# A change to a kernel

A Trainium2 kernel in Tile. Each change is traced through the code before it is run; then its result is given, and at the end why.

## The inputs

From the reference program:

~~~python
D_MODEL = 1024
BATCH = 1
SEQ = 2048
DEPTH = 1
ATTN_HEADS = 8
ATTN_KV_HEADS = 2
HEAD_DIM = 64
ATTN_GROUP = ATTN_HEADS // ATTN_KV_HEADS
ATTN_WIDTH = ATTN_HEADS * HEAD_DIM
KV_WIDTH = ATTN_KV_HEADS * HEAD_DIM
ROT_DIM = HEAD_DIM // 4
ROPE_THETA = 500000.0
IDX_HEADS = 4
IDX_DIM = 64
TOPK_MAX = 256
Q_BLOCK = 128
SSM_HEADS = 16
SSM_HEAD_DIM = 64
SSM_WIDTH = SSM_HEADS * SSM_HEAD_DIM
SSM_GROUPS = 4
SSM_HEADS_PER_GROUP = SSM_HEADS // SSM_GROUPS
SSM_STATE = 64
CONV_K = 4
CHUNK = 128
CONV_WIDTH = SSM_WIDTH + 2 * SSM_GROUPS * SSM_STATE
N_BRANCH = 2
EPS = 1e-6
SPLIT_SIZES = (ATTN_WIDTH, KV_WIDTH, KV_WIDTH, ATTN_WIDTH,
               IDX_HEADS * IDX_DIM, IDX_DIM, IDX_HEADS,
               SSM_WIDTH, SSM_WIDTH, SSM_GROUPS * SSM_STATE, SSM_GROUPS * SSM_STATE, SSM_HEADS,
               N_BRANCH * D_MODEL)
IN_WIDTH = sum(SPLIT_SIZES)
SPLIT_OFFSETS = tuple(int(o) for o in np.cumsum(SPLIT_SIZES)[:-1])
_drawn_inputs = setup_inputs
def setup_inputs(seed: int = 0) -> dict:
    key = jax.random.key(seed)
    ks = jax.random.split(key, 16)
    f32 = jnp.float32
    x = jax.random.normal(ks[0], (BATCH, SEQ, D_MODEL), f32)
    offset = jax.random.randint(ks[1], (BATCH, 1), 0, 4096, dtype=jnp.int32)
    positions = jnp.arange(SEQ, dtype=jnp.int32)[None, :] + offset
    norm_w = 1.0 + 0.02 * jax.random.normal(ks[2], (DEPTH, D_MODEL), f32)
    w_in = jax.random.normal(ks[3], (DEPTH, D_MODEL, IN_WIDTH), f32) * D_MODEL ** -0.5
    gate_bias = 0.01 * jax.random.normal(ks[4], (DEPTH, N_BRANCH * D_MODEL), f32)
    conv_w = jax.random.normal(ks[5], (DEPTH, CONV_K, CONV_WIDTH), f32) * CONV_K ** -0.5
    conv_b = 0.01 * jax.random.normal(ks[6], (DEPTH, CONV_WIDTH), f32)
    u = jax.random.uniform(ks[7], (DEPTH, SSM_HEADS), f32)
    dt0 = jnp.exp(u * (jnp.log(0.1) - jnp.log(0.001)) + jnp.log(0.001))
    dt_bias = dt0 + jnp.log(-jnp.expm1(-dt0))
    a_log = jnp.log(jax.random.uniform(ks[8], (DEPTH, SSM_HEADS), f32, 1.0, 16.0))
    d_skip = 1.0 + 0.1 * jax.random.normal(ks[9], (DEPTH, SSM_HEADS), f32)
    ssm_norm_w = 1.0 + 0.02 * jax.random.normal(ks[10], (DEPTH, SSM_WIDTH), f32)
    w_branch_a = jax.random.normal(ks[11], (DEPTH, ATTN_WIDTH, D_MODEL), f32) * ATTN_WIDTH ** -0.5
    w_branch_b = jax.random.normal(ks[12], (DEPTH, SSM_WIDTH, D_MODEL), f32) * SSM_WIDTH ** -0.5
    w_out = jax.random.normal(ks[13], (DEPTH, D_MODEL, D_MODEL), f32) * D_MODEL ** -0.5
    final_norm_w = 1.0 + 0.02 * jax.random.normal(ks[14], (D_MODEL,), f32)
    return {"x": x, "positions": positions, "norm_w": norm_w, "w_in": w_in, "gate_bias": gate_bias,
            "conv_w": conv_w, "conv_b": conv_b, "dt_bias": dt_bias, "a_log": a_log, "d_skip": d_skip,
            "ssm_norm_w": ssm_norm_w, "w_branch_a": w_branch_a, "w_branch_b": w_branch_b,
            "w_out": w_out, "final_norm_w": final_norm_w}
def setup_inputs(seed=0):
    import zlib
    import numpy as np
    out = dict(_drawn_inputs(seed))
    spreads = {}
    factors = {'norm_w': 3.604,
     'gate_bias': 27.472,
     'conv_b': 26.036,
     'ssm_norm_w': 94.564,
     'final_norm_w': 23.659,
     'd_skip': 27.241}
    for name, (base, spread) in spreads.items():
        noise = np.random.default_rng([zlib.crc32(name.encode()), seed]).standard_normal(out[name].shape)
        drawn = base * np.exp(spread * noise) if base else spread * noise
        out[name] = __import__('jax').numpy.asarray(drawn.astype(out[name].dtype))
    for name, factor in factors.items():
        out[name] = (out[name] * factor).astype(out[name].dtype)
    return out
~~~

## The kernel

This version passes the check below. Parts that the changes do not touch are left out, as marked.

~~~python
import math
from contextlib import ExitStack
import numpy as _np
import concourse.bass as bass
import concourse.tile as tile
from concourse import mybir
from concourse.masks import make_identity
FT = mybir.dt.float32
F16 = mybir.dt.float16
BF = mybir.dt.bfloat16
I32 = mybir.dt.int32
U8 = mybir.dt.uint8
I8 = mybir.dt.int8
AF = mybir.ActivationFunctionType
OP = mybir.AluOpType
AX = mybir.AxisListType
PSUM = bass.MemoryType.PSUM
DRAM = bass.MemoryType.DRAM
P = 128
S = 2048
D = 1024
NT = S // P
KC = D // P
H = 8
G = 2
HD = 64
IH = 4
NH = 16
# ... lines 29 to 32 left out
C_ZB, C_XB, C_BB, C_CB, C_DT, C_GT = 1604, 2628, 3652, 3908, 4164, 4180
TINY = 2.0 ** -126
BIG = 3.0e38
def MARK(label):
    pass
def _chain(*gens):
    for g in gens:
        yield from g
def _run_all(gen):
    while True:
        try:
            next(gen)
        except StopIteration as e:
            return e.value
def _take(gen, n):
    for _ in range(n):
# ... lines 49 to 62 left out
def _zip(a, b, na, nb):
    ia = ib = 0
    la = lb = True
    while la or lb:
        if la and (not lb or ia * nb <= ib * na):
            try:
                w = next(a)
                ia += 1
                yield w
            except StopIteration:
                la = False
        elif lb:
            try:
                w = next(b)
                ib += 1
                yield w
            except StopIteration:
                lb = False
def interleave(main, sides):
    total = max(1e-9, main[1])
    done, pos = 0.0, [0.0] * len(sides)
    for w in main[0]:
        done += w
        for k, (gen, ln) in enumerate(sides):
            while pos[k] is not None and pos[k] < ln * done / total:
                try:
                    pos[k] += next(gen)
                except StopIteration:
                    pos[k] = None
    for k, (gen, ln) in enumerate(sides):
        if pos[k] is not None:
            for _ in gen:
                pass
# ... lines 96 to 104 left out
XG = (0,), (1,), (2, 3)
SQE = "AVAA"
SPE = "PAAA"
TRE = "VA", "VA", "VA", "VA"
GB0 = 0
ORD = 'x0', 'p', 'b', 'x1', 'x2', 'x3', 'x'
# ... lines 111 to 131 stand in the diff
T_CNT = 4.5
F_FIN = 1.0
def hybrid_block(ctx, tc, a, out, dbg=None):
    nc = tc.nc
    V, A, PL, PE, SP = nc.vector, nc.scalar, nc.gpsimd, nc.tensor, nc.sync
    def pool(name, bufs, **kw):
        return ctx.enter_context(tc.tile_pool(name=name, bufs=bufs, **kw))
    x_d = a["x"][0]
    w_d = a["w_in"][0]
    cst = pool("cst", 1)
    dram = pool("dram", 1, space=DRAM)
    sm = pool("sm", 4)
    xctx = ExitStack()
    xp = xctx.enter_context(tc.tile_pool(name="xp", bufs=1))
    wpA = xctx.enter_context(tc.tile_pool(name="wpA", bufs=1))
    sctx = ExitStack()
    wsA = sctx.enter_context(tc.tile_pool(name="wsA", bufs=1))
    xsctx = ExitStack()
    xs = xsctx.enter_context(tc.tile_pool(name="xs", bufs=1))
    psc = ExitStack()
    psA = psc.enter_context(tc.tile_pool(name="psA", bufs=3, space=PSUM))
    psT = psc.enter_context(tc.tile_pool(name="psT", bufs=3, space=PSUM))
    psL = psc.enter_context(tc.tile_pool(name="psL", bufs=2, space=PSUM))
    def accps(shape, dt=FT):
        return psA.tile(shape, dt, name="acc", tag="acc")
    def trps(shape, dt=FT):
        return psT.tile(shape, dt, name="trp", tag="trp")
    def lgps0(shape, dt=FT):
        return psL.tile(shape, dt, name="lgp", tag="lgp")
    lgps = lgps0
    used = []
    wsc = cst.tile([P, 2 * 32], I32, name="wsc")
    wns = cst.tile([P, 32, KC], FT, name="wns")
    def pow2(f2, name):
        t = sm.tile([P, 1], I32, name=name + "t", tag="p2t")
        k = len(used)
        used.append(name)
# ... lines 169 to 183 left out
        for _ in range(3):
# ... lines 185 to 188 left out
    def weights_g(src, n, kc, name, stage, wp, wtag, junk=None):
# ... lines 190 to 198 left out
        ac = sm.tile([P, 1], FT, name=name + "a", tag="wac")
        A.activation(lo if junk is None else junk[0], st, AF.Square, accum_out=ac)
# ... lines 201 to 205 left out
        PE.matmul(pf, mxn, ac, start=True, stop=True)
# ... lines 207 to 246 left out
    id16 = cst.tile([P, P], F16, name="id16")
# ... lines 248 to 254 left out
    PL.affine_select(triu, triu, pattern=[[1, P]], compare_op=OP.is_ge, fill=0.0, base=0, channel_multiplier=-1)
# ... lines 256 to 267 left out
    mxs = mx[:, 1:2]
# ... lines 269 to 287 left out
        for _ in range(4):
# ... lines 289 to 301 left out
    def xstart():
# ... lines 303 to 305 left out
        def sq(k, o):
# ... lines 307 to 357 left out
        A.activation(th, xt, AF.Square, accum_out=ss)
        V.tensor_scalar(ss, ss, 2.0 ** -20 / D, EPS * 2.0 ** -20, OP.mult, OP.add)
        rs = rsqrt(ss, 1, "xr", p0)
        A.activation(th, xt, AF.Copy, scale=rs)
# ... lines 362 to 365 left out
    def proj(ps, i, hi, lo, first=True, last=True):
# ... lines 367 to 394 left out
    def dt_steps(b, pd):
# ... lines 396 to 413 left out
        A.activation(e, e, AF.Exp, scale=-1.0)
# ... lines 415 to 429 left out
        PE.matmul(pc, triu, fl(da), start=True, stop=True)
        V.tensor_copy(fl(acm[:, bs]), pc)
        pt_ = trps([P, N])
        PE.matmul(pt_, ones, fl(da), start=True, stop=True)
# ... lines 434 to 437 left out
        pv = pt_.rearrange("p (i j r) -> p i j r", j=NH // 2, r=2)
# ... lines 439 to 459 left out
    def conv(ps, m, cws, mi, cp, dst):
# ... lines 461 to 464 left out
        ac = cp.tile([P, 512], FT, name="cac", tag="cac")
# ... lines 466 to 471 left out
    def projT(ps, b, hi, lo, m, t0=0, t1=512):
# ... lines 473 to 490 left out
    X = {0}
    def load_i(c0, n, key, wp, tag, ws):
        MARK("ssdW")
        hi, lo, _, _ = yield from weights_g(w_d[:, c0:c0 + n], n, KC, key, ws, wp, tag)
        W[key] = hi, lo
    def load_dt(ws, wp):
        MARK("dt")
        hi, lo, _, inv = yield from weights_g(w_d[:, C_DT:C_DT + NH], NH, KC, "dt", ws, wp, "wd")
# ... lines 499 to 575 left out
        for hf in range(2):
# ... lines 577 to 579 left out
    def scan(u):
# ... lines 581 to 588 left out
        hs = slice(4 * g, 4 * g + 4)
# ... lines 590 to 639 left out
        def tail():
# ... lines 641 to 645 left out
            for k in range(4):
                MARK("ssdT")
                hl = sp.tile([P, 2, 256], F16, name="ohl")
# ... lines 649 to 682 left out
        while key not in W:
# ... lines 684 to 688 left out
    def idx_tiles(i0, i1, p1):
        for i in range(i0, i1):
# ... lines 691 to 698 left out
            hl = p1.tile([P, 6, 2, HD], F16, name="hl")
# ... lines 700 to 715 left out
    for k, _ in enumerate(xstart()):
# ... lines 717 to 719 left out
    if True:
        ra_ = dict(reuse_waits="tile")
        actx, cctx, ectx = ExitStack(), ExitStack(), ExitStack()
        sp = actx.enter_context(tc.tile_pool(name="sp", bufs=2, **ra_))
        xzp = actx.enter_context(tc.tile_pool(name="xzp", bufs=2, **ra_))
        bcp = actx.enter_context(tc.tile_pool(name="bcp", bufs=2, **ra_))
        cp = cctx.enter_context(tc.tile_pool(name="cp", bufs=2, **ra_))
        p0b = ectx.enter_context(tc.tile_pool(name="p0b", bufs=1, **ra_))
        pd = ectx.enter_context(tc.tile_pool(name="pd", bufs=1, **ra_))
        if True:
            xt_ = lambda *ts: _chain(*(xtile(i, p0b) for i in ts))
            wst = [_chain(load_z(0, wsA), load_x(1, wsA), load_z(1, wsA))]
            def x_stream():
                yield from xt_(4, 5)
                yield from dt_steps(0, pd)
                for b in range(1, 4):
                    yield from xt_(*range(max(6, 4 * b), 4 * b + 4))
                    X.add(b)
                    yield from dt_steps(b, pd)
            xst = x_stream()
            for u in range(-1, 15):
                tm = 20.6 if u % 2 == 0 else 30.8
                sides = []
                if u == -1:
                    sides.append((load_dt(pd, pd), 25))
                else:
                    while ("dt", u // 2 % 4) not in W:
                        next(xst, None)
                    sides.append((scan(u), 11))
                while (u + 1) // 2 % 4 not in X:
                    next(xst, None)
                if u == 9:
                    rope_tables(p0b.tile([P, D], FT, name="xt"))
                if u == 5:
                    wst[0] = _chain(load_bc(1, wsA), load_x(2, wsA), load_z(2, wsA), load_x(3, wsA), load_z(3, wsA))
                    next(wst[0], None)
                if u in (-1, 0, 6, 7, 8):
                    sides.append((_pace(wst[0], tm), tm))
                if u < 6:
                    sides.append((_pace(xst, tm), tm))
                if u == 14:
                    wst[0] = _chain(load_i(C_QI, 256, "iq", wpB, "w2", wsA), load_i(C_QI + 256, NI - 256, "ik", wpA, "w1", wsA))
                    sides.append((_pace(wst[0], tm), tm))
                    gz = projs(15)
                    interleave((_take(gz, 2), 10.2), sides)
# ... lines 765 to 767 left out
                    p1 = actx.enter_context(tc.tile_pool(name="p1a", bufs=2, **ra_))
                    interleave((_chain(gz, idx_tiles(0, NE, p1)), 10.4 + 3.4 * NE), [(scan_last(), SC15)])
                else:
                    interleave((gz if u == -1 else projs(u + 1), tm), sides)
        actx.close()
    psc.close()
    psA = psc.enter_context(tc.tile_pool(name="psA1", bufs=PA_, space=PSUM, reuse_waits="tile"))
    psT = psc.enter_context(tc.tile_pool(name="psT1", bufs=8 - PA_, space=PSUM, reuse_waits="tile"))
# ... lines 776 to 786 stand in the diff
    kk = kx.tile([P, 2, S], F16, name="kk")
    jkS = [kx.tile([P, KC, 256], I8, name="jkS")]
    for i in range(NE):
        load_k(i)
    MARK("topk")
    junkp = kx
    jkV = junkp.tile([P, S], U8, name="jkV")
    jkA = jkS[0].rearrange("p k n -> p (k n)")
    msk = dram.tile([NT, P, S], BF, name="msk")
    tie = junkp.tile([P, S], FT, name="tie")
    PL.iota(tie, pattern=[[1, S]], base=1, channel_multiplier=0, allow_small_or_imprecise_dtypes=True)
    V.tensor_scalar(tie, tie, -TINY, None, OP.mult)
# ... lines 799 to 812 stand in the diff
    cneg = cst.tile([P, 1], FT, name="cneg")
    V.memset(cneg, -(2.0 ** 60))
    nsel = cst.tile([P, NT], FT, name="nsel")
    V.memset(nsel, 0.0)
    bad = cst.tile([P, 1], I32, name="bad")
    qts = {}
    def load_q(i, lp):
        if i not in qts:
            qts[i] = lp.tile([P, IH, P], F16, name="qs", tag="qs")
            SP.dma_start_transpose(qts[i], hix[i, :, 0:IH * P])
        return qts[i]
    def scores(i, sc, lp, s1):
# ... lines 825 to 828 left out
        for c0 in range(0, n, 512):
            c1 = min(n, c0 + 512)
            for h in range(IH):
                ps = lgps([P, 512])
                PE.matmul(ps[:, :c1 - c0], qt[:, h], kk[:, 0, c0:c1], start=True, stop=False)
                PE.matmul(ps[:, :c1 - c0], qt[:, h], kk[:, 1, c0:c1], start=False, stop=True)
                r = lp.tile([P, 512], FT, name="r", tag="r")
                A.activation(r[:, :c1 - c0], ps[:, :c1 - c0], AF.Relu)
                V.scalar_tensor_tensor(sc[:, c0:c1], r[:, :c1 - c0], wix[:, i, h:h + 1],
                                       tie[:, c0:c1] if h == 0 else sc[:, c0:c1], OP.mult, OP.add,
                                       accum_out=s1[:, c0 // 512:c0 // 512 + 1] if h == IH - 1 else None)
# ... lines 840 to 844 left out
    nrm = cst.tile([P, 3], FT, name="nrm")
    od = dram.tile([P, 2, KC, D], F16, name="od")
    inv_o = []
    def early_weights():
# ... lines 849 to 853 left out
        for k, nm in enumerate(("w_branch_a", "w_branch_b", "w_out")):
# ... lines 855 to 863 left out
            ac = sm.tile([P, 1], FT, name=nm + "c", tag="wac")
# ... lines 865 to 874 left out
        for j in range(8):
# ... lines 876 to 878 left out
            hl = pre.tile([P, 2, KC, P], F16, name="phl", tag="phl")
# ... lines 880 to 885 left out
    def topk_group(tiles, scp, lp):
# ... lines 887 to 940 left out
        cnt, t1, t2, hf = st("cnt"), st("t1"), st("t2"), st("hf", 2)
        for ps_ in NPASS:
# ... lines 943 to 955 left out
                    V.tensor_scalar(t1, lo, TINY if ps_ == "P" else -2049 * TINY, None, OP.max)
# ... lines 957 to 970 left out
            V.tensor_tensor(MM[:, 1:6:2], bc_(cnt, 3), bc_(cg, 3), OP.is_ge)
            V.tensor_tensor(XX[:, 2:6], bc_(cf, 4), bc_(cnt, 4), OP.subtract)
            V.copy_predicated(SS, MM, XX)
            MMp = None if ps_ == "N" else MM
        V.reciprocal(cs, cs)
        cand = lp.tile([P, ng, 9], FT, name="cand", tag="cand")
        V.tensor_copy(cand[:, :, 0], hi[:, 0])
        for k, i in enumerate(tiles):
            n = (i + 1) * P
            V.scalar_tensor_tensor(ysc[:, :n], sct[i], hi[:, 0, k:k + 1], sct[i], OP.is_ge, OP.subtract, reverse1=True)
# ... lines 981 to 986 left out
        V.tensor_tensor(oh, kz[:, 2, None, 0:9].to_broadcast([P, ng, 9]), t1[:, 0, :, None].to_broadcast([P, ng, 9]), OP.is_equal)
        V.tensor_reduce(t2[:, 0], oh, axis=AX.X, op=OP.add)
        V.tensor_tensor(oh, oh, cand, OP.mult)
        V.tensor_reduce(t1[:, 0], oh, axis=AX.X, op=OP.add)
        V.tensor_scalar(t2, t2, 1e38, -1e38, OP.mult, OP.add)
        V.tensor_tensor(t1, t1, t2, OP.add)
        for k, i in enumerate(tiles):
            n = (i + 1) * P
            mk = ysc.bitcast(BF)[:, k % 3 * S:(k % 3 + 1) * S] if k % 3 < 2 else lp.tile([P, S], BF, name="mk", tag="mk", bufs=1)
            V.scalar_tensor_tensor(mk[:, :n], sct[i], t1[:, 0, k:k + 1], cneg.to_broadcast([P, n]), OP.is_lt, OP.mult,
                                   accum_out=nsel[:, i:i + 1])
            SP.dma_start(msk[i, :, :n], mk[:, :n])
            yield F_FIN * 1.1 * n / 960
            MARK("topk")
    def topk_stream():
        for lo_, hi_ in ((2, 9), (9, 13), (13, 16)):
            yield from topk_group(list(range(lo_, hi_)), scp, lp)
            yield 8.0
    MARK("sect")
    qd = dram.tile([NT, P, H * HD], FT, name="qd")
    zd = dram.tile([NT, P, H * HD], FT, name="zd")
# ... lines 1008 to 1015 stand in the diff
        nsec.append(name)
        return weights_g(w_d[:, c0:c0 + n], n, KC, name, wsA, wpA, f"w{1 - len(nsec) % 2}", jkS)
    class gates:
        def __init__(self, k):
            self.k = k
        def prep(self):
            k = self.k
            self.hi, self.lo, _, inv_g = yield from sect(C_GT + 256 * k, 256, f"gt{k}")
            self.gi = cst.tile([P, 1], FT, name=f"gi{k}")
            V.tensor_scalar(self.gi, inv_g, 2.0 ** -10, None, OP.mult)
            self.gb = (kv if k == 7 else ev).tile([P, 256], FT, name="gb", tag=f"gb{k // 7}")
            SP.dma_start(self.gb, a["gate_bias"][:, 256 * k:256 * k + 256].to_broadcast([P, 256]))
        def tile(self, i, ps):
            k = self.k
            t = ev.tile([P, 2, 256], FT, name="gt", bufs=GTB[0])
            V.scalar_tensor_tensor(t, ps, self.gi, self.gb[:, None, :].to_broadcast([P, 2, 256]), OP.mult, OP.add)
            A.activation(t, t, AF.Tanh, scale=0.5)
            SP.dma_start(gd[i:i + 2, :, 256 * k:256 * k + 256].rearrange("i p n -> p i n"), t)
    class silu_a:
        def __init__(self, k):
            self.k = k
        def prep(self):
            k = self.k
            self.hi, self.lo, _, inv = yield from sect(C_ZA + 256 * k, 256, f"za{k}")
            self.z = cst.tile([P, 1], FT, name=f"zi{k}")
            V.tensor_scalar(self.z, inv, 2.0 ** -11, None, OP.mult)
        def tile(self, i, ps):
            k = self.k
            t = ev.tile([P, 2, 256], FT, name="zt2", tag="gt", bufs=GTB[0])
            A.activation(t, ps, AF.Tanh, scale=self.z)
            V.scalar_tensor_tensor(t, t, 1.0, ps, OP.add, OP.mult)
            SP.dma_start(zd[i:i + 2, :, 256 * k:256 * k + 256].rearrange("i p n -> p i n"), t)
    class keys:
        def prep(self):
            self.hi, self.lo, _, self.inv = yield from sect(C_K, 256, "kv")
        def tile(self, i, ps):
            t = ev.tile([P, 2, 4, HD], FT, name="kvt", tag="gt", bufs=GTB[0])
# ... lines 1053 to 1065 stand in the diff
    class queries:
        def __init__(self, k):
            self.k = k
        def prep(self):
            k = self.k
            self.hi, self.lo, _, self.inv = yield from sect(C_Q + 256 * k, 256, f"q{k}")
        def tile(self, i, ps):
            k = self.k
            t = ev.tile([P, 2, 4, HD], FT, name="qt2", tag="gt", bufs=GTB[0])
            A.activation(t, ps.rearrange("p i (h d) -> p i h d", d=HD), AF.Copy, scale=2.0 ** -15)
            rope(t, 4, i, ev, 2)
            SP.dma_start(qd[i:i + 2, :, 256 * k:256 * k + 256].rearrange("i p n -> p i n"), t.rearrange("p i h d -> p i (h d)"))
    def project(secs, preps):
        for _ in preps[0]:
            pass
        for k, sec in enumerate(secs):
            nxt = preps[k + 1] if k + 1 < len(secs) else iter(())
            for i in range(0, NT, 2):
                MARK("sect")
                ps = accps([P, 2, 256])
                for h in range(2):
                    proj(ps[:, h], i + h, sec.hi, sec.lo, h == 0, h == 1)
                    if h == 1:
                        sec.tile(i, ps)
                    if i + h in ((SQ0, *range(PF0, PF0 + 10)) if k == 0 else range(10)):
                        next(nxt, None)
                    if i + h in ((13, 15) if k == 0 else (9, 13)) and k + 2 < len(secs):
# ... lines 1093 to 1098 stand in the diff
    secs = [gates(k) for k in range(7)] + zas + qs_ + [kvs, gates(7)]
    preps = [sec.prep() for sec in secs]
    for i, _ in enumerate(idx_tiles(NE, NT, p1)):
        for _ in range((1, 0, 1, 0, 2, 2, 2, 2, 0, 0)[i]):
            next(preps[0])
        if i == 9:
            next(preps[1])
    ictx.close()
    xsctx.close()
    ev = sctx.enter_context(tc.tile_pool(name="ev", bufs=1, reuse_waits="tile"))
    pre = kctx.enter_context(tc.tile_pool(name="pre", bufs=1, side="right"))
    scp = kctx.enter_context(tc.tile_pool(name="scp", bufs=1, side="right"))
    lp = kctx.enter_context(tc.tile_pool(name="lp", bufs=2, side="right"))
    ptk = project(secs, preps)
    for _ in _take(ptk, PRE):
        pass
    interleave((_take(ptk, NTK - PRE), (NTK - PRE) * 2.6), [(topk_stream(), TK), (early_weights(), 68)])
    ra = cst.tile([P, 1], FT, name="ra")
    io = cst.tile([P, 1], FT, name="io")
    kctx.close()
    wb = pool("wb", 1, side="right", reuse_waits="tile")
    wpa = [wb.tile([P, 4, D], F16, name=f"wpa{k}") for k in range(2)]
    wpb = [wb.tile([P, KC, D], F16, name=f"wpb{k}") for k in range(2)]
    def late_weights():
# ... lines 1123 to 1130 left out
        na, nb_ = wns[:, 30, :4], wns[:, 31, :KC]
        for k in range(2):
            V.tensor_scalar(na[:, 2 * k:2 * k + 2], zas[k].z.to_broadcast([P, 2]), s_a, None, OP.mult)
        V.tensor_scalar(nb_, snw, s_b, None, OP.mult)
        jobs = [(a["w_branch_b"][0], KC, nb_, wpb, q) for q in range(4)] + [(a["w_branch_a"][0], 4, na, wpa, q) for q in range(4)]
# ... lines 1136 to 1140 left out
        for k, (_, kc, ns, dst, q) in enumerate(jobs):
            st, cs_ = sts.pop(0), slice(256 * q, 256 * q + 256)
            if k == PNK:
                ne = sm.tile([P, NT], FT, name="ne")
                V.tensor_tensor(ne, nsel, kz[:, 3], OP.not_equal)
                nb = sm.tile([P, 1], FT, name="nb")
                V.tensor_reduce(nb, ne, axis=AX.X, op=OP.add)
                pn = trps([P, 1])
                PE.matmul(pn, ones, nb, start=True, stop=True)
                V.tensor_scalar(bad, pn, 0.5, None, OP.is_gt)
            for c in range(kc):
                PL.tensor_scalar(dst[0][:, c, cs_], st[:, c], ns[:, c:c + 1], 0.0, OP.mult, OP.add)
                V.scalar_tensor_tensor(dst[1][:, c, cs_], st[:, c], ns[:, c:c + 1], dst[0][:, c, cs_], OP.mult, OP.subtract)
                yield 1
            if k + 2 < len(jobs):
                sts.append(load(*jobs[k + 2]))
    with tc.tile_pool(name="wsF", bufs=2, side="right", reuse_waits="tile") as wsF:
        jkS[0] = wsF.tile([P, KC, 256], I8, name="jkS2", bufs=1)
# ... lines 1159 to 1173 stand in the diff
        return psF.tile(shape, FT, name="fi2", tag="fi2")
    def rowscale(f2, name, pool_):
        t = pool_.tile([P, 1], I32, name=name + "t", tag="rs1")
        s = pool_.tile([P, 1], I32, name=name + "s", tag=name + "s")
        v = pool_.tile([P, 1], I32, name=name + "v", tag=name + "v")
        V.tensor_scalar(t, f2.bitcast(I32), 24, None, OP.logical_shift_right)
# ... lines 1180 to 1184 left out
    def split_T(src, s, t, dst, nb, pe=False):
        A.activation(t[:, 0], src, AF.Copy, scale=s)
        n = nb * P // (2 if nb == KC else 1)
        for c in range(0, nb * P, n):
            V.scalar_tensor_tensor(t[:, 1, c:c + n], src[:, c:c + n], s, t[:, 0, c:c + n], OP.mult, OP.subtract)
# ... lines 1190 to 1193 left out
        m = KC // nb
        for hl in range(0, 2, m):
            pp = lgps2([P, m, nb, P], F16)
            for a in range(m):
                for k in range(nb):
                    PE.transpose(pp[:, a, k], t[:, hl + a, k * P:(k + 1) * P], id16)
# ... lines 1200 to 1300 stand in the diff
        va = ac.tile([P, 1], FT, name="va", bufs=NQ)
        V.tensor_copy(va, v_a)
        oT = ac.tile([P, 2, 4, P], F16, name="oT", bufs=NQ)
        yield
        yield from split_T(oaf, s_a, t, oT, 4, i == NT - 1)
# ... lines 1306 to 1351 stand in the diff
        MARK("finM")
        obt = fi.tile([P, 2, KC, P], F16, name="obt", bufs=1)
        SP.dma_start_transpose(obt.rearrange("p a k t -> p (a k) t"), obn[i].rearrange("t a d -> t (a d)"))
        mg = fi.tile([P, D], FT, name="mg", bufs=1)
        f2 = fi.tile([P, 2], FT, name="f2m")
        t = fi.tile([P, 2, D], F16, name="spm", bufs=1)
        for nh in range(2):
            cs_ = slice(512 * nh, 512 * nh + 512)
            gt = fi.tile([P, 2, 512], FT, name="gtl")
            SP.dma_start(gt, gd[i].rearrange("p (b n) -> p b n", b=2)[:, :, 512 * nh:512 * nh + 512])
            pa = fips([P, 512])
            for k in range(4):
                MARK("finM")
                PE.matmul(pa, oT[:, 0, k], wpa[0][:, k, cs_], start=(k == 0), stop=False)
                PE.matmul(pa, oT[:, 0, k], wpa[1][:, k, cs_], start=False, stop=False)
                PE.matmul(pa, oT[:, 1, k], wpa[0][:, k, cs_], start=False, stop=(k == 3))
                yield 0.64
            pb = fips([P, 512])
            for k in range(KC):
                MARK("finM")
                PE.matmul(pb, obt[:, 0, k], wpb[0][:, k, cs_], start=(k == 0), stop=False)
                PE.matmul(pb, obt[:, 0, k], wpb[1][:, k, cs_], start=False, stop=False)
                PE.matmul(pb, obt[:, 1, k], wpb[0][:, k, cs_], start=False, stop=(k == KC - 1))
                yield 0.64
            MARK("finM")
            f1 = fi.tile([P, 1], FT, name="f1")
# ... lines 1378 to 1381 left out
            A.activation(t[:, 1, cs_].bitcast(BF), mg[:, cs_], AF.Square, accum_out=f2[:, nh:nh + 1])
        V.tensor_tensor(f2[:, 0:1], f2[:, 0:1], f2[:, 1:2], OP.add)
        s_m, v_m = rowscale(f2[:, 0:1], "rm", fi)
        mT = fi.tile([P, 2, KC, P], F16, name="mT", bufs=1)
        yield from split_T(mg, s_m, t, mT, KC, i == NT - 1)
        st_[-1 - i] = (mT, v_m)
    def fin_O(i, fi):
        rows = slice(i * P, (i + 1) * P)
        mT, v_m = st_.pop(-1 - i)
        MARK("finO")
        xr = [fi.tile([P, 512], FT, name="xr", bufs=3) for _ in range(2)]
# ... lines 1393 to 1399 stand in the diff
            for k in range(KC):
                MARK("finO")
                PE.matmul(pq, mT[:, 0, k], wout[0][:, k, cs_], start=(k == 0), stop=False)
                PE.matmul(pq, mT[:, 0, k], wout[1][:, k, cs_], start=False, stop=False)
                PE.matmul(pq, mT[:, 1, k], wout[0][:, k, cs_], start=False, stop=(k == KC - 1))
                yield 0.64
            MARK("finO")
            f2 = fi.tile([P, 1], FT, name="f2")
            V.tensor_tensor(f2, v_m, io, OP.mult)
            V.scalar_tensor_tensor(xr[nh], pq, f2, xr[nh], OP.mult, OP.add)
            A.activation(sq, xr[nh], AF.Square, accum_out=s1[:, nh:nh + 1])
        V.tensor_scalar(s1[:, 0:1], s1[:, 0:1], s1[:, 1:2], None, OP.add)
        V.tensor_scalar(s1[:, 0:1], s1[:, 0:1], 1.0 / D, EPS, OP.mult, OP.add)
        rs = rsqrt(s1[:, 0:1], 1, "fr", fi)
        for nh in range(2):
            cs_ = slice(512 * nh, 512 * nh + 512)
# ... lines 1416 to 1423 stand in the diff
            for k in range(2):
                SP.dma_start(wout[k][:, c], od[:, k, c])
                yield
        SP.dma_start(fnw, a["final_norm_w"].rearrange("(o d) -> o d", o=1).to_broadcast([P, D]))
    def last(i):
        if i == NT - 1:
            flush()
        return
        yield
    def fin_stream(first):
        for i in range(NT):
            o = fin_O(i - 1, fi) if i else iter(())
            while i not in oTs:
                yield None
            if i == NT - 1:
                yield from _take(o, 8)
            mg_ = fin_M(i, fi)
            if i == 0:
                lw = load_out() if first else iter(())
                for w in mg_:
                    yield w
                    next(lw, None)
            elif i < NT - 1:
                yield from _take(mg_, MO)
                yield from _zip(mg_, o, ZM, 16)
            else:
                yield from mg_
                yield from o
        yield from fin_O(NT - 1, fi)
    GTB[0] = 4
    sctx.close()
# ... lines 1455 to 1495 stand in the diff
    def exact_topk(gp):
        nonlocal kk, tie, lgps
        lgps = lgps2
        kk = gp.tile([P, 2, S], F16, name="kk2", bufs=1)
        tie = gp.tile([P, S], FT, name="tie2", bufs=1)
        for i in range(NT):
            load_k(i)
        PL.iota(tie, pattern=[[1, S]], base=1, channel_multiplier=0, allow_small_or_imprecise_dtypes=True)
        V.tensor_scalar(tie, tie, -TINY, None, OP.mult)
        left = gp.tile([P, S], FT, name="left", bufs=1)
        PL.iota(left, pattern=[[-1, S]], base=S, channel_multiplier=0, allow_small_or_imprecise_dtypes=True)
        qts.clear()
        for i in range(2, NT):
            n = (i + 1) * P
            x = gp.tile([P, S], FT, name="xsc", tag="xsc", bufs=1)
            y = gp.tile([P, S], FT, name="ysc2", tag="ysc2", bufs=1)
            jk = gp.tile([P, S], U8, name="jk2", tag="jk2", bufs=1)
            s1 = gp.tile([P, 4], FT, name="s12", tag="s12")
            _run_all(scores(i, x, gp, s1))
# ... lines 1515 to 1519 left out
            for b in range(31, -1, -1):
# ... lines 1521 to 1523 left out
                V.tensor_scalar(jk[:, :n], x[:, :n], thr.bitcast(FT), 0.0, OP.is_ge, OP.add, accum_out=cnt)
                V.tensor_scalar(ge, cnt, 256.0, None, OP.is_ge)
# ... lines 1526 to 1531 left out
            V.tensor_scalar(jk[:, :n], x[:, :n], T, 0.0, OP.is_gt, OP.add, accum_out=cnt)
# ... lines 1533 to 1535 left out
            for b in range(11, -1, -1):
                V.tensor_scalar(t, t, 2.0 ** b, None, OP.add)
                V.tensor_scalar(jk[:, :n], y[:, :n], t, 0.0, OP.is_ge, OP.add, accum_out=cnt)
# ... lines 1539 to 1541 left out
            mk = gp.tile([P, S], BF, name="mk2", tag="mk2", bufs=1)
            V.scalar_tensor_tensor(mk[:, :n], x[:, :n], T, y[:, :n], OP.is_le, OP.mult)
            SP.dma_start(msk[i, :, :n], mk[:, :n])
    with tc.If(nc.values_load(bad[0:1, 0:1], min_val=0, max_val=1) > 0):
        with tc.tile_pool(name="gp", bufs=2) as gp:
# ... lines 1547 to 1550 left out
def _rank():
    from statistics import NormalDist
    n = _np.arange(1, S + 1)
# ... lines 1554 to 1556 left out
    c = _np.broadcast_to(_np.stack([k, -(2.0 ** 60) * _np.maximum((k + 1) * P - TOPK, 0)]), (P, 2, NT))
    return _np.ascontiguousarray(_np.concatenate([r, c], 1), dtype=_np.float32)
CONSTS = {"rank": _rank}
_INS = ["x", "positions", "norm_w", "w_in", "gate_bias", "conv_w", "conv_b", "dt_bias", "a_log", "d_skip",
        "ssm_norm_w", "w_branch_a", "w_branch_b", "w_out", "final_norm_w"]
# ... lines 1562 to 1568 stand in the diff
        arrays["in_" + name] = v
        aps[name] = nc.dram_tensor("in_" + name, v.shape, mybir.dt.from_np(v.dtype), kind="ExternalInput").ap()
    for name, f in CONSTS.items():
        v = f()
        arrays["in_" + name] = v
        aps[name] = nc.dram_tensor("in_" + name, v.shape, FT, kind="ExternalInput").ap()
    o = nc.dram_tensor("out_x", (S, D), FT, kind="ExternalOutput").ap()
# ... lines 1576 to 1579 left out
    return r.results[0]["out_x"].reshape(1, S, D)
~~~

## The check

Each version is built for the chip and then run in the instruction-level simulator with its race detector on. The run must end, and the outputs must be finite and agree with the reference within bounds. A version can fail by a data race, a semaphore race, a deadlock, NaN or inf, wrong values, a read of memory that it has not written, or a refusal by the build. The simulator fills memory that was never written with NaN and refuses most reads of bytes that still belong to an earlier tile. Tile gives a tile its slot at its first write; tiles of one tag take their slots in the order in which the code first writes them, while other ready work may be reordered; a deadlock over slots is found when the kernel is built. The race detector takes semaphore waits and drains, with what follows from them, as order. Queue order serves between TensorE's matmuls and transposes, except in the row-tile case below; on another engine it does not order a compute instruction's write after an earlier compute instruction's read, whatever the distance. It also counts as data races, when nothing orders them, two engines on one PSUM bank and 32-partition quadrant, reads included; two matmuls from different row tiles of one tiling mode into one bank and quadrant; and two Pool instructions in which different Q7 cores both read or both write the same 16 partitions, the cores being counted from each operand's start partition. A wait on an engine's compute instruction covers its earlier compute instructions. Most reads of SBUF or PSUM bytes last written under another tensor's name are refused, padding included.

## Change 1, to the kernel above

~~~diff
--- before.py
+++ after.py
@@ -111,21 +111,16 @@
 EK = 4
 PRE2 = 8
 PNK = 3
-PLD = 2
 SQ0 = 5
 PF0 = 6
 NA = 2
-LAG = 3
-PB = 3
+LAG = 2
+CH = 1024
+XB = 3
+TB = 4
 SPY = 2.0
-QY = 0.3
-PHA = 4
-PL_ = 2
-PQ_ = 2
-PM = 0
-XO = 0
+PL_ = 4
 PA_ = 6
-A_F = 1.2
 XT = 2.0, 8.0
 DVE0 = 1000.0
 T_OPS = 1.5
@@ -776,11 +771,6 @@
     lgps = accps
     MARK("idx")
     kv = pool("kv", 1, side="right", reuse_waits="tile")
-    lnb = kv.tile([P, 1], FT, name="lnb")
-    V.memset(lnb, 8 * math.log(2.0))
-    q2t = [kv.tile([P, H, P], F16, name="q2t")]
-    for t in q2t:
-        V.memset(t, 0.0)
     kctx = ExitStack()
     kx = kctx.enter_context(tc.tile_pool(name="kx", bufs=1, side="right", reuse_waits="tile"))
     p1 = ictx.enter_context(tc.tile_pool(name="p1", bufs=2, reuse_waits="tile"))
@@ -799,14 +789,9 @@
     cbias = cst.tile([P, P], FT, name="cbias")
     V.memset(cbias, 0.0)
     PL.affine_select(cbias, cbias, pattern=[[-1, P]], compare_op=OP.is_ge, fill=-BIG, base=0, channel_multiplier=1)
-    cmask = cst.tile([P, P], BF, name="cmask")
+    cmask = cst.tile([P, 2 * P], BF, name="cmask")
     V.memset(cmask, 0.0)
-    PL.affine_select(cmask, cmask, pattern=[[-1, P]], compare_op=OP.is_ge, fill=-(2.0 ** 60), base=0, channel_multiplier=1)
-    idb = cst.tile([P, P], BF, name="idb")
-    V.tensor_copy(idb, id16)
-    cmaskT = cst.tile([P, 1, P], BF, name="cmaskT")
-    V.memset(cmaskT, 0.0)
-    PL.affine_select(cmaskT[:, 0], cmaskT[:, 0], pattern=[[1, P]], compare_op=OP.is_ge, fill=-(2.0 ** 60), base=0, channel_multiplier=-1)
+    PL.affine_select(cmask[:, P:], cmask[:, P:], pattern=[[-1, P]], compare_op=OP.is_ge, fill=-(2.0 ** 60), base=0, channel_multiplier=1)
     ysc = junkp.tile([P, S], FT, name="ysc")
     kz = cst.tile([P, 4, NT], FT, name="kz")
     SP.dma_start(kz, a["rank"])
@@ -1008,8 +993,7 @@
     gd = dram.tile([NT, P, 2 * D], FT, name="gd")
     KK = kv.tile([P, G, 2, S], F16, name="KK")
     KHt, K2t = ([KK[:, g, j] for g in range(G)] for j in range(2))
-    Vt = kv.tile([P, NT, G, 130], F16, name="Vt")
-    V.memset(Vt, 1.0)
+    Vt = kv.tile([P, NT, G, 2 * HD], F16, name="Vt")
     nsec = []
     GTB = [3]
     def sect(c0, n, name):
@@ -1053,13 +1037,12 @@
             A.activation(t, ps.rearrange("p i (h d) -> p i h d", d=HD), AF.Copy, scale=2.0 ** -15)
             rope(t[:, :, 0:2], 2, i, ev, 2)
             ks = ev.tile([P, 2, G, 2, P], F16, name="kst", tag="gt", bufs=GTB[0])
-            PL.memset(ks[:, :, :, 1, 66:128], 0.0)
-            PL.memset(ks[:, :, :, 1, 64:66], 2.0 ** 15)
             for hf in range(2):
                 V.tensor_copy(ks[:, :, :, 0, hf * 64:hf * 64 + 64], t[:, :, 0:2])
-            V.tensor_tensor(ks[:, :, :, 1, 0:64], t[:, :, 0:2], ks[:, :, :, 0, 0:64], OP.subtract)
+            for hf in range(2):
+                V.tensor_tensor(ks[:, :, :, 1, hf * 64:hf * 64 + 64], t[:, :, 0:2], ks[:, :, :, 0, 0:64], OP.subtract)
             V.tensor_copy(Vt[:, i:i + 2, :, 0:64], t[:, :, 2:4])
-            V.tensor_tensor(Vt[:, i:i + 2, :, 65:129], t[:, :, 2:4], Vt[:, i:i + 2, :, 0:64], OP.subtract)
+            V.tensor_tensor(Vt[:, i:i + 2, :, 64:128], t[:, :, 2:4], Vt[:, i:i + 2, :, 0:64], OP.subtract)
             for k in range(2):
                 SP.dma_start_transpose(KK[:, :, :, (i + k) * P:(i + k + 1) * P].rearrange("p g j t -> p (g j) t"),
                                        ks[:, k].rearrange("p g j n -> p (g j n)"))
@@ -1093,6 +1076,7 @@
                         next(preps[k + 2])
                     yield 2.6
     qsc = [cst.tile([P, 1], FT, name=f"qsc{k}") for k in range(2)]
+    nqsc = [cst.tile([P, 1], FT, name=f"nqsc{k}") for k in range(2)]
     kvs = keys()
     qs_ = [queries(k) for k in range(2)]
     zas = [silu_a(k) for k in range(2)]
@@ -1159,15 +1143,15 @@
         interleave((_take(ptk, 192 - EK - NTK), (192 - EK - NTK) * 2.6), [(late_weights(), 48)])
     for k in range(2):
         V.tensor_scalar(qsc[k], qs_[k].inv, kvs.inv, HD ** -0.5 * 2.0 ** 10, OP.mult, OP.mult)
+        V.tensor_scalar(nqsc[k], qsc[k], -1.0, None, OP.mult)
     V.tensor_scalar(ra, ra, kvs.inv, None, OP.mult)
     MARK("wfin")
     psc.close()
     psL = pool("psL2", PL_, space=PSUM, reuse_waits="tile")
-    psQ = pool("psQ", PQ_, space=PSUM, reuse_waits="tile") if PQ_ else psL
     psO = pool("psO", 2, space=PSUM, reuse_waits="tile")
-    psA = psc.enter_context(tc.tile_pool(name="psS", bufs=6 - PL_ - PQ_, space=PSUM, reuse_waits="tile"))
+    psA = psc.enter_context(tc.tile_pool(name="psS", bufs=6 - PL_, space=PSUM, reuse_waits="tile"))
     fi = at = pw = None
-    lag = 1
+    wide = 2 * P
     def lgps2(shape, dt=FT):
         return psL.tile(shape, dt, name="lg2", tag="lg2")
     def fips(shape):
@@ -1200,101 +1184,88 @@
             A.copy(dst[:, hl:hl + m], pp)
             yield KC * 0.056
     NQ = 3
-    st_, oTs, mts = {}, {}, {}
-    def load_mt(i):
-        mts[i] = at.tile([P, NT, P], BF, name="mkt")
-        SP.dma_start_transpose(mts[i][:, 0:i + 1], msk[i, :, 0:(i + 1) * P])
-    def att_A(i):
+    st_, oTs, mks, Qs, pend, tails = {}, {}, {}, {}, [], []
+    LNB = 8 * math.log(2.0)
+    def load_mk(i):
+        mks[i] = at.tile([P, wide if wide < S else S], BF, name="mka")
+        SP.dma_start(mks[i][:, :(i + 1) * P], msk[i, :, :(i + 1) * P])
+    def prep_q(i):
         MARK("attA")
-        n = (i + 1) * P
-        nck = (n + 511) // 512
-        q32 = at.tile([P, H, HD], FT, name="q32")
+        q32 = at.tile([P, H, HD], FT, name="q32", bufs=1)
         SP.dma_start(q32.rearrange("p h d -> p (h d)"), qd[i])
-        mk = None
-        if i >= 2:
-            mk = at.tile([P, n if lag == 1 else S], BF, name="mka", bufs=1)
-            SP.dma_start(mk[:, :n], msk[i, :, :n])
-            if lag > 1:
-                load_mt(i)
         yield 1.0
         MARK("attA")
-        q1 = at.tile([P, H, 2, HD], F16, name="q1", bufs=1)
-        q2 = q2t[0]
+        while tails:
+            _run_all(tails.pop(0))
+        q1 = at.tile([P, H, 2, HD], F16, name="q1", tag="spa", bufs=1)
         V.tensor_copy(q1[:, :, 0], q32)
         V.tensor_tensor(q1[:, :, 1], q32, q1[:, :, 0], OP.subtract)
-        A.copy(q2[:, :, 0:64], q1[:, :, 0])
-        yield 0.5
-        MARK("attA")
-        Q1 = ac.tile([P, H, P], F16, name="Q1", bufs=2)
-        SP.dma_start_transpose(Q1, q1.rearrange("p h a d -> p (h a d)"))
-        yield QY
-        mxs_ = at.tile([P, H, 4], FT, name="mxs")
-        for h in range(H):
-            for c in range(nck):
-                MARK("attA")
-                c0, c1 = c * 512, min(n, c * 512 + 512)
-                ps = psQ.tile([P, 512], FT, name="lq", tag="lq" if PQ_ else "lg2")
-                PE.matmul(ps[:, :c1 - c0], Q1[:, h], KHt[h // 4][:, c0:c1], start=True, stop=True)
-                jk = pw.tile([P, 512], BF, name="jk", tag="jk", bufs=1)
-                if i >= 2:
-                    V.tensor_tensor_reduce(jk[:, :c1 - c0], ps[:, :c1 - c0], mk[:, c0:c1], 1.0, -BIG, OP.add, OP.max, mxs_[:, h, c:c + 1])
-                else:
-                    if i == 1:
-                        V.tensor_reduce(mxs_[:, h, 1:2], ps[:, 0:P], axis=AX.X, op=OP.max)
-                    V.tensor_tensor_reduce(jk[:, :P], ps[:, n - P:n], cmask, 1.0, -BIG, OP.add, OP.max, mxs_[:, h, 0:1])
-                yield (c1 - c0) / 2400
-        MARK("attA")
-        rm = at.tile([P, H], FT, name="rm")
-        V.tensor_reduce(rm, mxs_[:, :, :(2 if i == 1 else nck)], axis=AX.X, op=OP.max)
-        V.tensor_scalar(rm, rm, -(2.0 ** -15), None, OP.mult)
-        V.tensor_copy(q2[:, :, 64], rm)
-        V.tensor_tensor(q2[:, :, 65], rm, q2[:, :, 64], OP.subtract)
-        yield 0.5
-        MARK("attA")
-        Q2 = ac.tile([P, H, P], F16, name="Q2", bufs=2)
-        SP.dma_start_transpose(Q2, q2.rearrange("p h n -> p (h n)"))
-        st_[i] = (Q1, Q2)
-        yield 0.5
-    pend, plo, tails = [], [], []
-    def pv():
-        MARK("attB")
-        if len(plo) >= (PLD if lag > 1 else 1):
-            pv_lo()
-        i, g, j, ph, pl, B = pend.pop(0)
-        if j == 0:
-            B["po"] = [psO.tile([P, 2, 256], FT, name="po", tag="po") for _ in range(2)]
-        for h in range(4):
-            PE.matmul(B["po"][h // 2][:, h % 2, 0:129], ph[:, h], Vt[:, j, g, 0:129], start=(j == 0 and h % 2 == 0), stop=False)
-        plo.append((i, g, j, pl, B))
-        while j == i and plo:
-            pv_lo()
-    def pv_lo():
-        i, g, j, pl, B = plo.pop(0)
-        po, oa = B["po"], B["oa"]
-        for h in range(4):
-            PE.matmul(po[h // 2][:, h % 2, 0:65], pl[:, h], Vt[:, j, g, 0:65], start=False, stop=(j == i and h % 2 == 1))
-        if j == i:
+        Qs[i] = ac.tile([P, H, P], F16, name="Q1", bufs=2)
+        SP.dma_start_transpose(Qs[i], q1.rearrange("p h a d -> p (h a d)"))
+        yield 2.0
+    def weights_h(i, h, B):
+        n = (i + 1) * P
+        g = h // 4
+        xm = pw.tile([P, wide], FT, name="xm", bufs=XB if wide == S else 2)
+        mxs_ = at.tile([P, 4], FT, name="mxs", bufs=4)
+        c = 0
+        for c0 in range(0, n, 512):
+            MARK("attL")
+            c, c1 = c0 // 512, min(n, c0 + 512)
+            ps = lgps2([P, 512])
+            PE.matmul(ps[:, :c1 - c0], Qs[i][:, h], KHt[g][:, c0:c1], start=True, stop=False)
+            PE.matmul(ps[:, :c1 - c0], Qs[i][:, h], K2t[g][:, c0:c1], start=False, stop=True)
+            mk = mks[i][:, c0:c1] if i >= 2 else cmask[:, 2 * P - n:]
+            V.tensor_tensor_reduce(xm[:, c0:c1], ps[:, :c1 - c0], mk, 1.0, mxs_[:, c - 1:c] if c else -BIG, OP.add, OP.max, mxs_[:, c:c + 1])
+            yield (c1 - c0) * 0.85e-3
+        yield None
+        MARK("attL")
+        nb = at.tile([P, 1], FT, name="nb", bufs=4)
+        V.tensor_scalar(nb, mxs_[:, c:c + 1], nqsc[g], LNB, OP.mult, OP.add)
+        A.activation(xm[:, :n], xm[:, :n], AF.Exp, bias=nb, scale=qsc[g], accum_out=B["den"][:, h:h + 1])
+        parts = []
+        for k0 in range(0, n, CH):
+            w = min(CH, n - k0)
+            hl = pw.tile([P, 2 * min(CH, wide)], F16, name="hl", bufs=2)
+            A.copy(hl[:, :w], xm[:, k0:k0 + w])
+            PL.tensor_tensor(hl[:, w:2 * w], xm[:, k0:k0 + w], hl[:, :w], OP.subtract)
+            pT = pw.tile([P, 2 * min(CH, wide) // P, P], F16, name="pT", bufs=TB)
+            SP.dma_start_transpose(pT[:, :2 * w // P], hl[:, :2 * w])
+            parts.append((k0 // P, w // P, pT))
+        pend.append((i, h, parts, B))
+    def values_h():
+        i, h, parts, B = pend.pop(0)
+        g, r = h // 4, h % 4
+        if r == 0:
+            B["po"] = psO.tile([P, 4, P], FT, name="po", tag="po")
+        po = B["po"]
+        for j0, nb_, pT in parts:
+            for b in range(nb_):
+                MARK("attV")
+                j = j0 + b
+                PE.matmul(po[:, r], pT[:, b], Vt[:, j, g], start=(r == 0 and j == 0), stop=False)
+                PE.matmul(po[:, r, 0:HD], pT[:, nb_ + b], Vt[:, j, g, 0:HD], start=False, stop=(r == 3 and j == i))
+                if b % 4 == 3 or b == nb_ - 1:
+                    yield (b % 4 + 1) * 0.086
+        if r == 3:
+            if g == 0:
+                while tails:
+                    _run_all(tails.pop(0))
+                B["oa"] = at.tile([P, H, HD], FT, name="oa", bufs=1)
+            MARK("attV")
             rc = at.tile([P, 4], FT, name="rc")
-            for b in range(2):
-                pob = po[b]
-                oag = oa[:, 4 * g + 2 * b:4 * g + 2 * b + 2]
-                rcb = rc[:, 2 * b:2 * b + 2]
-                V.reciprocal(rcb, pob[:, :, 64])
-                if XO == 2:
-                    for h in range(2):
-                        A.activation(oag[:, h], pob[:, h, 0:64], AF.Copy, scale=rcb[:, h:h + 1])
-                        V.scalar_tensor_tensor(oag[:, h], pob[:, h, 65:129], rcb[:, h:h + 1], oag[:, h], OP.mult, OP.add)
-                else:
-                    V.tensor_copy(oag, pob[:, :, 0:64])
-                    V.tensor_tensor(oag, oag, pob[:, :, 65:129], OP.add)
-                    (V if XO else PL).tensor_tensor(oag, oag, rcb[:, :, None].to_broadcast([P, 2, HD]), OP.mult)
+            oag = B["oa"][:, 4 * g:4 * g + 4]
+            V.reciprocal(rc, B["den"][:, 4 * g:4 * g + 4])
+            A.copy(oag, po[:, :, 0:HD])
+            V.tensor_tensor(oag, oag, po[:, :, HD:2 * HD], OP.add)
+            PL.tensor_tensor(oag, oag, rc[:, :, None].to_broadcast([P, 4, HD]), OP.mult)
             if g == G - 1:
                 tails.append(tail(i, B))
     def tail(i, B):
-        MARK("attB")
+        MARK("attT")
         oaf = B["oa"].rearrange("p h d -> p (h d)")
         V.tensor_tensor(oaf, oaf, B["za"].rearrange("p h d -> p (h d)"), OP.mult)
-        t = at.tile([P, 2, H * HD], F16, name="spa", bufs=1)
+        t = at.tile([P, 2, H * HD], F16, name="spa", tag="spa", bufs=1)
         f2 = at.tile([P, 1], FT, name="f2a")
         A.activation(t[:, 1].bitcast(BF), oaf, AF.Square, accum_out=f2)
         s_a, v_a = rowscale(f2, "ra", at)
@@ -1306,46 +1277,22 @@
         oTs[i] = (oT, va)
     def flush():
         while pend:
-            pv()
+            _run_all(values_h())
         while tails:
             _run_all(tails.pop(0))
-    def att_B(i):
-        Q1, Q2 = st_.pop(i)
-        mt = mts.pop(i, None)
-        MARK("attB")
-        B = {"za": at.tile([P, H, HD], FT, name="za"), "oa": at.tile([P, H, HD], FT, name="oa", bufs=1)}
+    def att(i):
+        B = {"den": at.tile([P, H], FT, name="den", bufs=2), "za": at.tile([P, H, HD], FT, name="za")}
         SP.dma_start(B["za"].rearrange("p h d -> p (h d)"), zd[i])
-        for g in range(G):
-            for j in range(i + 1):
-                MARK("attB")
-                js = slice(j * P, (j + 1) * P)
-                hs = slice(4 * g, 4 * g + 4)
-                ps = lgps2([P, 4, P])
-                masked = i >= 2 or j == i
-                PE.matmul(ps, KHt[g][:, js], Q1[:, hs], start=True, stop=False)
-                onP = masked and j % 8 < PM
-                PE.matmul(ps, K2t[g][:, js], Q2[:, hs], start=False, stop=not onP)
-                p32 = pw.tile([P, 4, P], FT, name="p32", bufs=PB if lag > 1 else 2)
-                if masked:
-                    mb = (mt[:, j:j + 1] if i >= 2 else cmaskT).to_broadcast([P, 4, P])
-                    if onP:
-                        PE.matmul(ps, idb, mb, start=False, stop=True)
-                    else:
-                        V.tensor_tensor(p32, ps, mb, OP.add)
-                A.activation(p32, p32 if masked and not onP else ps, AF.Exp, bias=lnb, scale=qsc[g])
-                ph = pw.tile([P, 4, P], F16, name="ph", bufs=lag + 1 if lag > 1 else 2)
-                pl = pw.tile([P, 4, P], F16, name="pl", bufs=lag + 1 + PLD if lag > 1 else 3)
-                if j % 4 < PHA:
-                    A.copy(ph, p32)
-                else:
-                    PL.tensor_scalar(ph, p32, 1.0, 0.0, OP.mult, OP.add)
-                PL.tensor_tensor(pl, p32, ph, OP.subtract)
-                pend.append((i, g, j, ph, pl, B))
-                if len(pend) > lag:
-                    pv()
+        n = i + 1
+        for h in range(H):
+            v = values_h() if len(pend) >= (LAG if wide == S else 1) else iter(())
+            ws = weights_h(i, h, B)
+            for w in _zip(iter(lambda: next(ws), None), v, (n + 3) // 4, (n + 3) // 4):
                 if tails and next(tails[0], True) is True:
                     tails.pop(0)
-                yield 1.0
+                yield w
+            for _ in ws:
+                pass
     def fin_M(i, fi):
         rows = slice(i * P, (i + 1) * P)
         oT, v_a = oTs.pop(i)
@@ -1393,7 +1340,7 @@
         for nh in range(2):
             SP.dma_start(xr[nh], x_d[rows, 512 * nh:512 * nh + 512])
         s1 = fi.tile([P, 2], FT, name="s1")
-        sq = fi.tile([P, 512], BF, name="sq", bufs=1)
+        sq = fi.tile([P, 512], I8, name="sq", bufs=1)
         for nh in range(2):
             cs_ = slice(512 * nh, 512 * nh + 512)
             pq = fips([P, 512])
@@ -1416,8 +1363,8 @@
             V.scalar_tensor_tensor(xr[nh], xr[nh], rs, fnw[:, cs_], OP.mult, OP.mult)
             SP.dma_start(out[rows, cs_], xr[nh])
         yield 0.1
-    tA = lambda i: 2.0 + QY + 8 * (i + 1) * P / 2400
-    tB = lambda i: 2.0 * (i + 1)
+    tA = 3.0
+    tB = lambda i: 8 * (i + 1) * (0.85 * 0.128 + 0.086)
     T_FIN = 12 * 2 * 0.64 + 8 * 2 * 0.64 + 1.4
     def load_out():
         for c in range(KC):
@@ -1455,41 +1402,43 @@
     ac = pool("ac", 1, side="right", reuse_waits="tile")
     def early_att():
         for i in range(NA):
-            yield from att_A(i)
-            yield from att_B(i)
+            yield from prep_q(i)
+            yield from att(i)
             flush()
-        yield from att_A(NA)
+        yield from prep_q(NA)
     with tc.tile_pool(name="ev2", bufs=1, reuse_waits="tile") as ev, tc.tile_pool(name="at0", bufs=1, reuse_waits="tile") as at, \
             tc.tile_pool(name="pw0", bufs=2, reuse_waits="tile") as pw:
         ea = early_att()
         next(ea)
         for _ in _take(ptk, PRE2):
             pass
-        interleave((ptk, (16 + EK - PRE2) * 2.6), [(ea, sum(tA(i) + tB(i) for i in range(NA)) + tA(NA) - 1)])
+        interleave((ptk, (16 + EK - PRE2) * 2.6), [(ea, sum(tA + tB(i) for i in range(NA)) + tA - 1)])
     xctx.close()
     psc.close()
-    psF = pool("psF", 6 - PL_ - PQ_, space=PSUM, reuse_waits="tile")
+    psF = pool("psF", 6 - PL_, space=PSUM, reuse_waits="tile")
     wf = pool("wf", 1, reuse_waits="tile")
     wout = [wf.tile([P, KC, D], F16, name=f"wo{k}") for k in range(2)]
     fnw = wf.tile([P, D], FT, name="fnw")
     def attention(first):
-        nonlocal fi, at, pw, lag
-        lag = LAG
+        nonlocal fi, at, pw, wide
+        wide = S
         with tc.tile_pool(name="fi", bufs=2, reuse_waits="tile") as fi, tc.tile_pool(name="at", bufs=2, reuse_waits="tile") as at, \
                 tc.tile_pool(name="pw", bufs=3, reuse_waits="tile") as pw:
             if not first:
-                _run_all(att_A(0))
+                _run_all(prep_q(0))
             i0 = NA if first else 0
             if first:
-                load_mt(NA)
+                load_mk(NA)
             fs = fin_stream(first)
             wt = [max(tB(i), T_MIN) for i in range(NT)]
             rate = (NT - 1) * T_FIN / sum(wt[i0:])
             for i in range(i0, NT):
                 sides = [(_pace(fs, rate * wt[i]), rate * wt[i])]
                 if i + 1 < NT:
-                    sides.append((att_A(i + 1), A_F * tA(i + 1)))
-                interleave((_chain(att_B(i), last(i)), tB(i)), sides)
+                    if i + 1 >= 2 and i + 1 not in mks:
+                        load_mk(i + 1)
+                    sides.append((prep_q(i + 1), 1.25 * tA))
+                interleave((_chain(att(i), last(i)), tB(i)), sides)
             for _ in fs:
                 pass
     attention(True)
@@ -1562,7 +1511,7 @@
 def kernel(**inputs):
     import concourse.bacc as _bacc
     from concourse.bass_utils import run_bass_kernel_spmd as _run
-    nc = _bacc.Bacc("TRN2", target_bir_lowering=False, num_devices=1)
+    nc = _bacc.Bacc("TRN2", target_bir_lowering=False, num_devices=1, dynamic_dma_scratch_size=512)
     arrays, aps = {}, {}
     for name in _INS:
         v = _np.ascontiguousarray(inputs[name])
~~~

### Trace

1. The hunks in order.
 - Constants: `LAG = 2`, `CH`, `XB`, `TB` come in and `PL_` becomes 4.
 - `lnb` and `q2t` go.
 - `cmask` becomes [P, 2P]; `idb` and `cmaskT` go.
 - `Vt` shrinks to 128 columns and loses its memset.
 - `keys.tile` fills both halves of the low key row and columns 64:128 of `Vt`.
 - `nqsc` is added.
 - PSUM pools: `psQ` goes; `psL` 4, `psO` 2, `psS`/`psF` 2.
 - Attention becomes `load_mk`, `prep_q`, `weights_h`, `values_h`, `att`, with dicts `mks` and `Qs`, and tags `mka`, `spa`, `xm`, `hl`, `pT`, `den`, `oa`.
 - `sq` becomes I8; `tA`/`tB` are re-estimated; the drivers change; the DMA scratch size becomes 512.

2. `cmask`: only columns 128:256 get the affine select. At i=0, n=128, the slice is `cmask[:, 128:]`, causal. At i=1, n=256, it is the whole tile, zeros then causal. Both are one chunk, so `cmask[:, 2 * P - n:]` matches `c1 - c0`.

3. Keys and `Vt`. Is every byte that is read written? `ks[..., 0, :]` is filled by two copies and `ks[..., 1, :]` by two subtractions, each reading row 0 columns 0:64 after their copy. `Vt` columns 0:64 and 64:128 are written for each pair i, i+1, so the dropped memset leaves no gap. Q is [qhi|qlo], K rows are [khi|khi] and [klo|klo]; the two matmuls sum to the full product.

4. PSUM count: 4 + 2 + 2 = 8 banks, and `po` [P, 4, P] fp32 is 2048 bytes, one bank. `start=(r == 0 and j == 0)` clears the bank's bits once. The first matmul for r=1 finds its columns clear and overwrites; the low matmul then adds on 0:64. The Trainium skill's PSUM page gives this idiom for groups in disjoint columns. Accepted.

5. `weights_h` numerically. `tensor_tensor_reduce` starts from -BIG for c=0 and from `mxs_[:, c - 1:c]` after, so at n=2048 column 3 holds the maximum. `nb` is -max·qsc + 8 ln 2, so the exponential peaks at 256 and fits fp16. `den` carries the same factor, and V's scale goes on through `ra` as before. The masked -2^60 gives zero. All Pool operands (`xm`, `hl`, `oag`, `rc`) are in SBUF.

6. `pT` slots. At n=2048 a head has two parts, and TB=4. In head h, `values_h` for h-2 is exhausted by `_zip` before the trailing `for _ in ws` creates h's parts. Live: two of h-1 plus two of h, which is four. At n=1152 the parts are 1024 and 128, again two. With `wide` at 256, `hl` is [P, 512] and `pT` [P, 4, P]; n=256 fills both exactly. `hl` and `xm` are consumed within the head that writes them.

7. `spa` (bufs=1) is shared by `q1` and the tail's `t`. `prep_q` runs `while tails: _run_all(tails.pop(0))` before writing `q1`, and issues the transposing DMA without a yield between. A half-run tail is therefore completed first. `oa` (bufs=1) is made only after the same drain in `values_h`. `za`(i) is used by tail(i), drained during att(i+1), before za(i+2). These close. `Qs` has two slots: Qs[3] takes Qs[1]'s slot after att(1) has been written out, and a second pass rewrites every key.

8. Space. `xm` 24 KiB, `hl` 8, `pT` 16; `at` loses its transposed mask, while `Q2`, `q2t` and the constants go. The cut scratch returns about 15.5 KiB from 16. The other pools' totals cannot be formed from the printed lines. Whether any Pool-queue DMA needs the scratch is not visible either.

9. `mks`. Who removes its entries? `load_mk` stores `mks[i] = at.tile(...)`; `weights_h` reads `mks[i][:, c0:c1]`; nothing printed pops or clears. The old code used `mts.pop(i, None)` and made `mka` afresh per block. As `mks` is a new name, an unchanged left-out line cannot clear it.
 First pass: `load_mk(2)`, then att(2) loads 3, att(3) loads 4, up to 15. With bufs=2, tile 4 needs tile 2's slot, and att(2)'s reads of it precede that. In that pass alone the rotation is sound.

10. The second pass. `attention(first)` has a path for `first` false: `_run_all(prep_q(0))`, `i0 = 0`. The guarded fallback under `tc.If` rewrites `msk`, and that path serves it; its call sits in left-out lines, so the call itself is not visible. There, at i=1, the test `i + 1 >= 2 and i + 1 not in mks` finds 2 present and skips the load, likewise for 3 to 15. Then `weights_h(2, ...)` reads the first pass's `mks[2]`, whose `at` pool has closed.

11. What does that do when built? Python unrolls both passes whatever `bad` will be at run time. Tile makes a tile's release depend on all its accessors. Tile 2's accessors then include a read inside the later If block. Tile 4's first write, in the first pass, needs the slot of tile 2 or 3, and both have such late readers. The If block is scheduled as one unit; its attention needs results that come after tile 4. So tile 4 waits on the block, and the block comes after tile 4's pass: a cycle over slots. If the access after the pool's close is itself refused, the build ends in a refusal instead; if neither, the stale read lies in a branch that a zero `bad` skips.

12. Remaining places. `sq` as I8 is a junk output of a Square whose accumulator is what is used. `oT` and `va` keep NQ=3; pacing depends on `T_MIN`, which is left out. Transposes are all issued from SP, one stream.

13. Weighing. The arithmetic, PSUM groups and first-pass slots hold. The one fault found is the mask dictionary that outlives its pool, met when the kernel is built, if the left-out lines call the second pass. The forecast is a slot deadlock found by the build, with a refusal next; a pass stays possible, since the fallback call is unseen.

Verdict before the run: it deadlocks (chance of passing: 40 in 100).

### Result

The version deadlocked.

~~~text
DeadlockException: Deadlock detected!
Tile mka_18916 (needed by I-18917, InstDMACopy from kernel.py::1191) is waiting for a slot of tag 'mka' (without tag= or offset=, a tile's tag is its name) of pool 'at' (bufs=2); all of that tag's slots are held by mka_18572, mka_18574.
Tile lg2_19400 (needed by I-19401, InstMatmult from kernel.py::1216) is waiting for a slot of tag 'lg2' (without tag= or offset=, a tile's tag is its name) of pool 'psL2' (bufs=4); all of that tag's slots are held by lg2_19306, lg2_19340, lg2_19357, lg2_19378.
Tile za_20154 (needed by I-20155, InstDMACopy from kernel.py::1285) is waiting for a slot of tag 'za' (without tag= or offset=, a tile's tag is its name) of pool 'at' (bufs=2); all of that tag's slots are held by za_19302, za_19710.
Tile q32_20184 (needed by I-20185, InstDMACopy from kernel.py::1195) is waiting for a slot of tag 'q32' (without tag= or offset=, a tile's tag is its name) of pool 'at' (bufs=1); all of that tag's slots are held by q32_19724.
Tile obt_20838 (needed by I-20839, InstDmaTransposeAnt from kernel.py::1301) is waiting for a slot of tag 'obt' (without tag= or offset=, a tile's tag is its name) of pool 'fi' (bufs=1); all of that tag's slots are held by obt_20268.
Tile gtl_20843 (needed by I-20844, InstDMACopy from kernel.py::1308) is waiting for a slot of tag 'gtl' (without tag= or offset=, a tile's tag is its name) of pool 'fi' (bufs=2); all of that tag's slots are held by gtl_20273, gtl_20492.
Tile xr_20905 (needed by I-20907, InstDMACopy from kernel.py::1341) is waiting for a slot of tag 'xr' (without tag= or offset=, a tile's tag is its name) of pool 'fi' (bufs=3); all of that tag's slots are held by xr_20367, xr_20368, xr_20904.
If the tiles on a line above must be live at the same time, raise bufs= for their tag or give some of them another tag.
  line 1525, in kernel: with tile.TileContext(nc) as tc:
~~~

## Trying a fix

Steps 10 and 11 found it: `mka_18572` and `mka_18574` are first-pass `mks[2]` and `mks[3]`, held for second-pass readers; `mka_18916` is `mks[4]`. The `lg2`, `za` and `q32` waits stand behind it. Each entry must go after its block, as `mts.pop` once did.

~~~diff
--- before.py
+++ after.py
@@ -1294,4 +1294,5 @@
             for _ in ws:
                 pass
+        mks.pop(i, None)
     def fin_M(i, fi):
         rows = slice(i * P, (i + 1) * P)
~~~

All eight heads have issued their mask reads when `att` reaches the pop, and `values_h` reads no mask, so no key is missed. The second pass then finds `mks` empty and loads its own tiles, and tile 4 waits only for the reads of `att(2)`. No tile or byte is added. The space totals and any need for the reduced DMA scratch stay unseen, and a later fault may have been hidden; a pass is more likely than not. Chance of passing: 71 in 100.

The patched version passed the check.

The pass confirms that the uncleared entries were the fault; the patch cures it and gives up nothing of the change. It was not run on a chip. "Each entry must go after its block" is too strong: one clearing per pass, or dropping the guard, would also let the second pass load its own tiles. "No tile or byte is added" is false: the second pass now makes mask tiles 2 to 15 and their loads.

## Why change 1 failed

Tile makes a tile's release depend on all its accessors, wherever the code that reads it was traced. A slot can therefore not rotate within one pass while a later pass still reads its tile.

In the base kernel, `att_A` called `load_mt(i)` without a `not in` guard and made `mka` afresh for each masked block, so a second pass loaded its own masks; `mts.pop(i, None)` also emptied the dictionary.

On a chip. The build stops while the instructions are being ordered, so no program exists and nothing reaches a chip.

The trace in hindsight. The forecast was right. Step 11 decided it, on the facts of steps 9 and 10, which hold: the uncleared dictionary, the guard that skips loads, and the release that waits for every reader.

The second call of `attention` sat in left-out lines, as step 10 said; the one-line repair supports it. Step 11's alternative of a build refusal did not occur first. The patched version's pass settles, under this check, step 8's doubts about space and the reduced DMA scratch. The value of `bad` in that run is not shown, so the pass shows that the guarded second pass builds, not that it was executed. No second fault showed.

To carry over. When a change keeps tiles in a Python dictionary guarded by `not in`, check whether a function traced twice finds the first trace's tiles there. A read in the second trace holds their slots and can block the first trace's own rotation.
